# A change to a kernel

A Trainium2 kernel in raw Bass. Each change is traced through the code before it is run; then its result is given, and at the end why.

## The inputs

From the reference program:

~~~python
D_MODEL = 1024
BATCH = 1
SEQ = 256
DEPTH = 1
N_FOX_HEADS = 8
FOX_HEAD_DIM = 64
FOX_WIDTH = N_FOX_HEADS * FOX_HEAD_DIM
N_DIFF_HEADS = 4
DIFF_QK_DIM = 64
DIFF_V_DIM = 2 * DIFF_QK_DIM
DIFF_QK_WIDTH = N_DIFF_HEADS * 2 * DIFF_QK_DIM
DIFF_WIDTH = N_DIFF_HEADS * DIFF_V_DIM
MIX_WIDTH = FOX_WIDTH + DIFF_WIDTH
IN_SIZES = (FOX_WIDTH, FOX_WIDTH, FOX_WIDTH, N_FOX_HEADS,
            DIFF_QK_WIDTH, DIFF_QK_WIDTH, DIFF_WIDTH)
IN_WIDTH = sum(IN_SIZES)
IN_SPLITS = tuple(int(v) for v in np.cumsum(IN_SIZES)[:-1])
ROPE_THETA = 500000.0
ROPE_DIM = DIFF_QK_DIM // 4
D_FF = 2816
FFN_RESIDUAL_WEIGHT = 0.5
Q_BLOCK = 128
RMS_EPS = 1e-6
HG_HEADS = 8
HG_DK = 128
HG_DV = 128
HG_WIDTH = HG_HEADS * HG_DK
HG_CHUNK = 64
AT_HEADS = 8
AT_DH = 128
AT_WIDTH = AT_HEADS * AT_DH
MOBA_BLOCK = 256
MOBA_TOPK = 3
Q_CHUNK = 16
REL_BUCKETS = 32
REL_MAX_DIST = 128
D_FF_2 = -(-8 * D_MODEL // (3 * 256)) * 256
N_BRANCH = 2
NORM_EPS = 1e-6
IN_COLS = sum(IN_SIZES_2)
def setup_inputs(seed=0):
    out = dict(first_inputs(seed))
    for name, value in second_inputs(seed + 1).items():
        if name != "x":
            out[name + "_2"] = value
    return out
def setup_inputs(seed=0):
    import zlib
    import numpy as np
    out = dict(_drawn_inputs(seed))
    spreads = {}
    factors = {'ffn1_post_g': 3.858,
     'mix_post_g': 3.547,
     'fox_forget_b': 8.0,
     'diff_lambda_q1': 8.0,
     'diff_subln_g': 4.626,
     'ffn2_pre_g': 5.476,
     'ffn2_post_g': 7.928,
     'attn_norm_g_2': 5.625,
     'hg_out_norm_g_2': 8.0,
     'q_norm_g_2': 8.0,
     'k_norm_g_2': 8.0,
     'rel_bias_table_2': 5.003,
     'ffn_norm_g_2': 5.363}
    for name, (base, spread) in spreads.items():
        noise = np.random.default_rng([zlib.crc32(name.encode()), seed]).standard_normal(out[name].shape)
        drawn = base * np.exp(spread * noise) if base else spread * noise
        out[name] = __import__('jax').numpy.asarray(drawn.astype(out[name].dtype))
    for name, factor in factors.items():
        out[name] = (out[name] * factor).astype(out[name].dtype)
    return out
~~~

## The kernel

This version passes the check below. Parts that the changes do not touch are left out, as marked.

~~~python
from contextlib import ExitStack
import numpy as np
import concourse.bass as bass
from concourse import mybir
F32 = mybir.dt.float32
F32R = mybir.dt.float32r
BF16 = mybir.dt.bfloat16
U8 = mybir.dt.uint8
ALU = mybir.AluOpType
ACT = mybir.ActivationFunctionType
AX = mybir.AxisListType.X
P = 128
S = 256
TT = S // P
D = 1024
KT = D // P
D_FF = 2816
FC = 256
NC = D_FF // FC
BLK = 512
RING = 3
PIECE = 2048
EPS = 1e-6
LAM_INIT = 0.2
ROPE_THETA = 500000.0
# ... lines 26 to 35 left out
PROJ = 9 * 1024
# ... lines 37 to 50 left out
FILLS = [BY_HALF if u in (T_WOUT, T_WOUT2) else BY_TILE for u in range(9)]
C_ID, C_TRI, C_ONES, C_MASK, C_COS, C_SIN = 0, 128, 256, 384, 512, 528
# ... lines 53 to 58 left out
G_TURN, G_QG, G_KG, G_GAM, G_END = 0, 72, 73, 74, 90
def constants():
# ... lines 61 to 66 left out
    inv = np.float32(ROPE_THETA) ** (-np.arange(0, 16, 2, dtype=np.float32) / np.float32(16))
# ... lines 68 to 84 left out
def build(nc, x_d, wg_d, wu_d, wd_d, win_d, wout_d, win2_d, whg_d, wat_d, wout2_d,
          fixed_d, rows_d, post_d, rel_d, level_d, hot_d, out_d, row_d, skew_d):
    with ExitStack() as ctx:
        def sb(name, shape, dt=F32):
            return ctx.enter_context(nc.sbuf_tensor(name, shape, dt))
        def sem(name):
            return ctx.enter_context(nc.semaphore(name))
        x = sb("x", [P, TT, D])
        raw = sb("raw", [P, RING, PIECE])
        whi = sb("whi", [P, RING, PIECE], F32R)
        wlo = sb("wlo", [P, RING, PIECE], F32R)
        act_hi = sb("act_hi", [P, KT, S], F32R)
        act_lo = sb("act_lo", [P, KT, S], F32R)
        rows = sb("rows", [P, R_END])
        fixed = sb("fixed", [P, C_END + G_END])
        cst, cols = fixed[:, 0:C_END], fixed[:, C_END:C_END + G_END]
        level = sb("level", [P, len(LEVELS), P], U8)
        hot = sb("hot", [REL_BUCKETS, S])
        rel = sb("rel", [REL_BUCKETS, 8])
        id16 = sb("id16", [P, P], BF16)
        mask16 = sb("mask16", [P, P], BF16)
        xs = sb("xs", [P, TT, D])
        tmp = sb("tmp", [P, 2, BLK])
        junk = sb("junk", [P, D], BF16)
        post = sb("post", [P, D])
        with nc.sbuf_tensor("proj_rounded", [P, TT, PROJ], F32R) as proj_rounded:
            pass
        proj = sb("proj", [P, TT, PROJ])
        fgw = sb("fgw", [P, KT, 8])
        fgw_hi = sb("fgw_hi", [P, KT, 8], F32R)
        fgw_lo = sb("fgw_lo", [P, KT, 8], F32R)
        lf = sb("lf", [P, 5, TT, 8])
        lb = sb("lb", [P, 8, 8])
        lam = sb("lam", [P, 8])
        sums = sb("sums", [P, 60])
# ... lines 120 to 125 stand in the diff
        den = sb("den", [P, 4])
# ... lines 127 to 132 stand in the diff
        q_sb = sb("att_q", [P, 2, S])
        k_sb = sb("att_k", [P, 2, S])
        e_sb = sb("att_e", [P, 2, 3 * P])
        pT_sb = sb("att_pT", [P, 2, 3 * P])
        dec_sb = sb("att_dec", [P, 2, 3 * P])
        qd_sb = dec_sb[:, :, :].rearrange("p a n -> p (a n)")[:, 0:2 * S].rearrange("p (a n) -> p a n", a=2)
        acc = ctx.enter_context(nc.psum_tensor("acc", [P, TT, 2, BLK], F32))
        gu = ctx.enter_context(nc.psum_tensor("gu", [P, TT, BLK], F32))
        tp = ctx.enter_context(nc.psum_tensor("tp", [P, 2, BLK], F32))
        def block_banks(g):
            b = g - 6
            if b < 6:
                return [gu, acc[:, 0, :, :], acc[:, 1, :, :], tp, acc[:, 0, :, :], tp][g] if b < 0 else \
                    [gu, acc[:, 0, :, :], acc[:, 1, :, :]][b % 3]
            return [gu, tp][b % 2] if b < 14 else [acc[:, 0, :, :], tp][b % 2]
        FORMER = {4: 1, 5: 3, 9: 6, 10: 7, 11: 8, 12: 9, 14: 12, 15: 13, 16: 14, 17: 15, 18: 16, 19: 17, 21: 19, 22: 20, 23: 21}
        def heads(ap, n):
            return ap.rearrange("p (h n) -> p h n", h=n)
        idn = cst[:, C_ID:C_ID + P]
        tri = cst[:, C_TRI:C_TRI + P]
        ones = cst[:, C_ONES:C_ONES + P]
        x_in = [sem(f"x_in{t}") for t in range(TT)]
        head_in, bias_parts_in, tail_in = sem("head_in"), sem("bias_parts_in"), sem("tail_in")
        raw_in = [sem(f"raw_in{s}") for s in range(RING)]
        hi_ready, lo_ready, piece_used = sem("hi_ready"), sem("lo_ready"), sem("piece_used")
        row_product, row_copied, row_padded = sem("row_product"), sem("row_copied"), sem("row_padded")
        row_out, rows_spread, bias_in, post_in = sem("row_out"), sem("rows_spread"), sem("bias_in"), sem("post_in")
        dve_setup, act_setup = sem("dve_setup"), sem("act_setup")
        src_ready, turn_full, turn_scaled = sem("src_ready"), sem("turn_full"), sem("turn_scaled")
        act_hi_ready, act_lo_ready = sem("act_hi_ready"), sem("act_lo_ready")
# ... lines 163 to 168 stand in the diff
        gate_rows, gate_copied = sem("gate_rows"), sem("gate_copied")
        gate_product, gate_abs, gate_log = sem("gate_product"), sem("gate_abs"), sem("gate_log")
        log_f_ready, decay_sum, aug_ready, padded = (
            sem("log_f_ready"), sem("decay_sum"), sem("aug_ready"), sem("padded"))
        lb_in, lb_exp, lam_in, lam_exp = sem("lb_in"), sem("lb_exp"), sem("lam_in"), sem("lam_exp")
        roped, moba_normed = sem("roped"), sem("moba_normed")
        qkT_full, qT_ready, kT_ready = sem("qkT_full"), sem("qT_ready"), sem("kT_ready")
        scores_done, logits_ready = sem("scores_done"), sem("logits_ready")
        max_found, nmax_ready, exp_done = sem("max_found"), sem("nmax_ready"), sem("exp_done")
        rden_ready, lam_scaled, other_scaled = sem("rden_ready"), sem("lam_scaled"), sem("other_scaled")
        pT_full, pT_a, pT_d, pv_done, o_out = sem("pT_full"), sem("pT_a"), sem("pT_d"), sem("pv_done"), sem("o_out")
        hg_sig, hg_turned, hg_q_turned, hg_f, hg_q0 = (
            sem("hg_sig"), sem("hg_turned"), sem("hg_q_turned"), sem("hg_f"), sem("hg_q0"))
        hg_q, hg_k, hg_tot, hg_prod, hg_copied = (
            sem("hg_q"), sem("hg_k"), sem("hg_tot"), sem("hg_prod"), sem("hg_copied"))
        hg_cross, hg_o, hg_gate, hg_out = sem("hg_cross"), sem("hg_o"), sem("hg_gate"), sem("hg_out")
        merge_gates, merged = sem("merge_gates"), sem("merged")
        out_in = sem("out_in")
        block = ctx.enter_context(nc.Block())
        def landed(k, r):
            return 32 * (k // RING + 1) + 32 * r
        turned = acc[:, 1, :, :]
        def late(p):
            return (tp if p in (5, 7) else gu)[:, 0, :]
        def early(p):
            return (tp if p in (5, 7) else gu)[:, 1, 0:S]
        def o_bank(p):
            return acc[:, 0, p % 2, :] if 4 <= p < 8 else gu[:, 0, :]
# ... lines 197 to 210 left out
        def win_place(b, t):
            if b < 2:
                return heads(proj[:, t, b * 8 * AUG:(b + 1) * 8 * AUG], 8)[:, :, 0:64]
            return proj[:, t, FV + (b - 2) * BLK:FV + (b - 1) * BLK]
        def fill_bank(u, i):
            if u == T_WOUT and i < 2:
                return acc[:, 0, i, :]
            return {T_WHG: acc[:, 1, :, :], T_WAT: gu, T_WOUT2: gu}.get(u, tp)[:, i % 2, :]
        def turned_place(u, t, h):
            if u in (T_WHG, T_WOUT2):
                return [heads(proj_rounded[:, t, col + h * BLK:col + (h + 1) * BLK], 4) for col in (HF, HG)]
            return [a[:, 4 * h:4 * h + 4, t * P:(t + 1) * P] for a in (act_hi, act_lo)]
# ... lines 223 to 228 stand in the diff
        norms = []
        for name in ("pre0", "post0", "pre1", "diff", "post1", "pre2", "post2", "pre3", "moba_q", "moba_k", "hg",
                     "pre4"):
            if name == "diff":
                norms.append((name, 0, 2, 8, 1 / 128))
            elif name in ("moba_q", "moba_k"):
                norms += [(name, t, (26 if name == "moba_q" else 42) + 8 * t, 8, 1 / 128) for t in range(TT)]
            else:
                norms += [(name, t, 10 + 8 * t, 8, 1 / 128) if name == "hg" else
                          (name, t, t + (POST if name[:4] == "post" else 0), 1, 1 / D) for t in range(TT)]
        def norm_n(name, t=0):
            return [(m, a) for m, a, *_ in norms].index((name, t)) + 1
# ... lines 241 to 245 left out
        def tot_of(n, t):
# ... lines 247 to 250 left out
            at = 512 - (1024 >> (n - 1))
            return post[:, t * 512 + at:t * 512 + at + (1024 >> n)]
        @block.sync
        def _(sp):
            def load(k, r, parts):
                if k >= RING:
                    sp.wait_ge(lo_ready, k - RING + 1 + 3 * r)
                for dst, src in parts:
                    sp.dma_start(dst, src).then_inc(raw_in[k % RING], 16)
            def gate_up(f, k, r, c, j):
                dst = raw[:, k % RING, :].rearrange("p (k n) -> p k n", k=4)
                load(k, r, [(dst[:, :, w * FC:(w + 1) * FC],
                             m.rearrange("(k p) n -> p k n", p=P)[:, 4 * j:4 * j + 4, bass.ds(c * FC, FC)])
                            for w, m in enumerate((wg_d[f], wu_d[f]))])
            def down(f, k, r, c):
                dst = raw[:, k % RING, :].rearrange("p (k n) -> p k n", k=2)
                load(k, r, [(dst[:, w, :], wd_d[f][bass.ds(c * FC + w * P, P), :]) for w in range(2)])
# ... lines 268 to 280 left out
            def wide(w, k, r, col, j):
                dst = raw[:, k % RING, :].rearrange("p (k n) -> p k n", k=4)
                src = w.rearrange("(k p) n -> p k n", p=P)
                load(k, r, [(dst[:, 2 * a:2 * a + 2, :], src[:, 4 * j + 2 * a:4 * j + 2 * a + 2, bass.ds(col, BLK)])
                            for a in range(2)])
# ... lines 286 to 292 left out
            def post_gain(m):
                if m:
                    sp.wait_ge(x_ready, TT * m)
                else:
                    sp.wait_ge(dve_setup, 1)
                sp.dma_start(post[:, :], post_d[m:m + 1, :].to_broadcast([P, D])).then_inc(post_in, 16)
# ... lines 299 to 312 left out
            for t in range(TT):
                sp.wait_ge(x_ready, 4 * TT + t + 1)
# ... lines 315 to 317 left out
        def _(pe):
# ... lines 319 to 322 left out
            def half(k, r, banks, j, t, u=None, tiles=range(4)):
                if t == 0 and tiles[0] == 0:
                    pe.wait_ge(lo_ready, k + 1 + 3 * r)
                w_hi = whi[:, k % RING, :].rearrange("p (k n) -> p k n", k=4)
                w_lo = wlo[:, k % RING, :].rearrange("p (k n) -> p k n", k=4)
                for a in tiles:
                    f = 4 * j + a
                    hi, lo = (place[:, a, :] for place in turned_place(u, t, j))
                    mm = three(banks[:, t, :], hi, lo,
                               w_hi[:, a, :], w_lo[:, a, :], start=(f == 0), stop=(f == KT - 1))
                if t and tiles[-1] == 3:
                    mm.then_inc(piece_used, 1)
                return mm
            def wide(k, r, banks, j):
                half(k, r, banks, j, 0)
                half(k, r, banks, j, 1)
# ... lines 339 to 347 left out
            def fill(u, i, src):
# ... lines 349 to 352 left out
                for a in range(4):
                    mm = pe.transpose(fill_bank(u, i)[:, a * P:(a + 1) * P], src(t, 4 * h + a), idn)
# ... lines 355 to 360 left out
            def turn_x(u, t):
                if u == T_FFN1:
                    pe.wait_ge(x_in[t], 16)
                else:
                    pe.wait_ge(x_ready, TT * X_TURNS.index(u) - TT + t + 1)
                fills(u, lambda t, k: x[:, t, k * P:(k + 1) * P], 2 * t, 2 * t + 1)
            def start_block(u, n0, banks, meanwhile=lambda: None):
                turn_x(u, 0)
                meanwhile()
                filled(u, 1)
                half(n0, 0, banks, 0, 0)
                turn_x(u, 1)
                filled(u, 2)
                mm = half(n0 + 1, 0, banks, 1, 0)
                if u in (T_FFN1, T_FFN2, T_FFN3):
                    mm.then_inc(gu_first, 1)
                filled(u, 3)
                half(n0, 0, banks, 0, 1)
                filled(u, 4)
                half(n0 + 1, 0, banks, 1, 1)
            def from_proj(col):
# ... lines 382 to 421 stand in the diff
                step(n0 + 2, 0, 1, True)
# ... lines 423 to 445 stand in the diff
                for n in range(2):
                    for h in range(1 if kind == 1 else 2):
                        for t in range(TT):
                            if kind == 0:
                                src = proj[:, t, ((FQ, FK)[n] + (2 * i + h) * AUG):((FQ, FK)[n] + (2 * i + h + 1) * AUG)]
                            else:
                                col = (DQ, DK)[n] + i * P if kind == 1 else (AQ, AK)[n] + i * S + h * P
                                src = proj[:, t, col:col + P]
                            mm = pe.transpose(turned[0:src.shape[1], n, h * S + t * P:h * S + (t + 1) * P], src, idn)
                mm.then_inc(qkT_full, 1)
            def scores(p):
# ... lines 457 to 462 left out
                for h in range(2):
                    q = (qd_sb if kind == 1 else q_sb)[0:rows_used, h, :]
                    k = k_sb[0:rows_used, 0 if kind == 1 else h, :]
                    lt, el = late(p)[:, h * S:(h + 1) * S], early(p)[:, h * P:(h + 1) * P]
                    mm = pe.matmul(lt, q[:, P:S], k, start=True, stop=kind == 2)
                    if kind < 2:
                        mm = pe.matmul(lt[:, P:S], id16[:, :], mask16[:, :], start=False, stop=True)
# ... lines 470 to 575 left out
            def bias_rows():
                pe.wait_ge(bias_parts_in, 16 * 2)
                pe.matmul(acc[0:8, 0, 0, 0:S], rel[:, :], hot[:, :], start=True, stop=True).then_inc(row_product, 1)
# ... lines 579 to 582 left out
            for f in range(KT):
                hi, lo = act_hi[:, f, :], act_lo[:, f, :]
# ... lines 585 to 599 left out
            pe.matmul(tp[:, 1, 8:16], tri, f[1], start=False, stop=True).then_inc(decay_sum, 1)
# ... lines 601 to 623 left out
            for t in range(TT):
                for b in range(2):
                    mm = half(N_WOUT + 2 + b, 0, acc[:, :, b, :], 1, t)
                if t == 0:
                    mm.then_inc(acc_first, 1)
# ... lines 629 to 701 left out
            for t in range(TT):
                for b in range(2):
                    mm = half(N_WOUT2 + 2 + b, 0, acc[:, :, b, :], 1, t, T_WOUT2)
                if t == 0:
                    mm.then_inc(acc_first, 1)
# ... lines 707 to 709 left out
        def _(act):
            def hi(k, r=0):
                act.wait_ge(raw_in[k % RING], landed(k, r))
                if k >= RING:
                    act.wait_ge(piece_used, k - RING + 1 + 3 * r)
                act.activation(whi[:, k % RING, :], raw[:, k % RING, :], ACT.Copy).then_inc(hi_ready, 1)
            def fills(u, *which):
                if u in TURN_AFTER:
                    act.wait_ge(piece_used, TURN_AFTER[u])
# ... lines 719 to 723 left out
            def x_sums(m, t):
                if m:
                    act.wait_ge(x_ready, TT * (m - 1) + t + 1)
                else:
                    act.wait_ge(x_in[t], 16)
                if m or t:
                    act.wait_ge(row_sums, row_n(f"pre{m}", t) - 1)
                act.activation(junk[:, :], x[:, t, :], ACT.Square, accum_out=sums[:, t:t + 1]).then_inc(row_sums, 1)
            def acc_ready(j, t):
                if t == 0:
                    act.wait_ge(acc_first, j + 1)
                else:
                    act.wait_ge(piece_used, ACC_AFTER[j])
            def acc_sums(m, t):
                acc_ready(m, t)
                act.wait_ge(row_sums, row_n(f"post{m}", t) - 1)
                act.activation(junk[:, :], acc[:, t, :, :].rearrange("p b n -> p (b n)"), ACT.Square,
                               accum_out=sums[:, POST + t:POST + t + 1]).then_inc(row_sums, 1)
            def norms_between(m, u, n1):
                if m in (0, 1, 2):
                    acc_sums(m, 0)
                hi(n1 + 1)
                if m in (0, 1, 2):
                    acc_sums(m, 1)
                fills(u, 0, 1)
                x_sums(m + 1, 0)
                hi(n1 + 2)
                fills(u, 2, 3)
# ... lines 752 to 803 stand in the diff
                act.activation(dst, heads(src, 8) if len(dst.shape) == 3 else src, ACT.Copy, scale=rstd[:, 0:1])\
                   .then_inc(evac_a, 1)
            def block_out(n0, g0, h):
                j = h // 2
                if h % 2 and j % 2:
                    b = j // 2
                    evac(g0 + b, n0 + j + 1, win_place(b, 0) if g0 == 0 else proj[:, 0, b * BLK:(b + 1) * BLK])
            def next_hi(n0, g0, h):
                if h % 2:
                    hi(n0 + h // 2 + RING)
            def after(n0, g0, h):
                block_out(n0, g0, h)
                next_hi(n0, g0, h)
            def q_out(p):
                act.wait_ge(qkT_full, p + 1)
                if p // 4 == 1:
                    act.activation(qd_sb[0:64, 0, :], turned[0:64, 0, 0:S], ACT.Copy, scale=FOX_SCALE)
                    act.activation(qd_sb[64:P, 1, :], turned[64:P, 0, 0:S], ACT.Copy, scale=FOX_SCALE).then_inc(qT_ready, 1)
                else:
                    r = AUG if p < 4 else P
                    act.activation(q_sb[0:r, :, :], heads(turned[0:r, 0, :], 2), ACT.Copy,
                                   scale=FOX_SCALE if p < 4 else cols[:, G_QG:G_QG + 1]).then_inc(qT_ready, 1)
            def exps(p):
# ... lines 827 to 831 left out
                for h in range(2):
# ... lines 833 to 836 left out
                    last = act.activation(e_sb[:, h, S:3 * P], el, ACT.Exp, bias=nmx[:, n + 2 + h:n + 3 + h],
                                          accum_out=den[:, 2 + h:3 + h])
                last.then_inc(exp_done, 1)
            def weights_out(p):
# ... lines 841 to 843 left out
                act.activation(pT_sb[:, 0, :], turned[:, 0, 0:3 * P], ACT.Copy).then_inc(pT_a, 1)
# ... lines 845 to 889 left out
            act.activation(proj[0:8, 0, 0:S], acc[0:8, 0, 0, 0:S], ACT.Copy).then_inc(row_copied, 1)
# ... lines 891 to 894 left out
            act.activation(fgw_hi[:, :, :], fgw[:, :, :], ACT.Copy).then_inc(act_setup, 1)
            ffn(0, N_FFN1)
            act.wait_ge(row_out, 16)
            act.dma_start(skew_d.rearrange("(p h n) -> p h n", p=P, h=8),
                          row_d.rearrange("(o h) n -> o h n", o=1).to_broadcast([P, 8, TOEP])).then_inc(rows_spread, 16)
            hi(N_WIN)
            norms_between(0, T_WIN, N_WIN)
            act.wait_ge(rstd_ready, norm_n("pre1", 0))
# ... lines 903 to 931 left out
            act.wait_ge(rstd_ready, norm_n("pre3", 0))
# ... lines 933 to 940 left out
            for t in range(TT):
                act.activation(xs[:, t, :], proj[:, t, HF:HF + D], ACT.Sigmoid)
                act.activation(proj[:, t, HF:HF + D], proj[:, t, HF:HF + D], ACT.Sigmoid, scale=-1.0)
                act.activation(proj[:, t, HQ:HQ + D], proj[:, t, HQ:HQ + D], ACT.Copy, scale=HG_SCALE).then_inc(hg_sig, 1)
# ... lines 945 to 1010 left out
        def _(pool):
            steps = [0]
            def link(ins):
                steps[0] += 1
                ins.then_inc(pool_step, 1)
                pool.wait_ge(pool_step, steps[0])
            def norm(name, tile=None):
                for m, t, col, n, inv in norms:
                    if m != name or tile not in (None, t):
                        continue
                    if name[:2] in ("pr", "po"):
# ... lines 1022 to 1030 stand in the diff
                ins = pool.tensor_tensor(wlo[:, k % RING, s], raw[:, k % RING, s], whi[:, k % RING, s].bitcast(F32),
                                         ALU.subtract)
                if b:
                    ins.then_inc(lo_ready, 1)
                else:
                    link(ins)
            def norms_between(m, n1):
                if m < 3:
                    norm(f"post{m}", 0)
                pool.wait_ge(lo_ready, n1 + 1)
                rest_of(n1 + 1, 0)
                if m < 3:
                    norm(f"post{m}", 1)
                rest_of(n1 + 1, 1)
                norm(f"pre{m + 1}")
            link(pool.memset(mhalf[:, :], -0.5))
# ... lines 1047 to 1051 left out
            pool.dma_start(rows[:, :], rows_d.to_broadcast([P, R_END])).then_inc(tail_in, 16)
            pool.dma_start(post[:, 0:len(LEVELS) * P], level_d).then_inc(tail_in, 16)
            norm("pre0")
# ... lines 1055 to 1070 left out
            pool.wait_ge(lo_ready, N_WOUT + 2)
# ... lines 1072 to 1076 left out
            for n in range(2, len(LEVELS) + 2):
# ... lines 1078 to 1080 left out
                for t in range(TT if n <= len(LEVELS) else 1):
# ... lines 1082 to 1085 left out
                    pool.tensor_tensor(k, k, tot.to_broadcast([P, D // (2 * m), m]), ALU.mult).then_inc(hg_k, 1)
            norm("moba_k")
            for t in range(TT):
                v = heads(proj[:, t, AK:AK + D], 8)
                ins = pool.tensor_tensor(v, v, per(rstd[:, 42 + 8 * t:50 + 8 * t], P), ALU.mult)
# ... lines 1091 to 1100 left out
        def _(dve):
            steps = [0]
            def link(ins):
                steps[0] += 1
                ins.then_inc(dve_step, 1)
                dve.wait_ge(dve_step, steps[0])
            def lo(k, r=0):
                dve.wait_ge(hi_ready, k + 1 + 3 * r)
                dve.tensor_tensor(wlo[:, k % RING, :], raw[:, k % RING, :], whi[:, k % RING, :].bitcast(F32),
                                  ALU.subtract).then_inc(lo_ready, 1)
            def fills(u, *which):
                for first in which[::2]:
                    for i in (first, first + 1):
# ... lines 1114 to 1117 left out
                        at = G_TURN + 8 * u + 4 * FILLS[u][i][1]
                        dve.tensor_tensor(heads(tmp[:, f % 2, :], 4), heads(fill_bank(u, i), 4),
                                          per(cols[:, at:at + 4], P), ALU.mult).then_inc(turn_scaled, 1)
                    for i in (first, first + 1):
                        f = turn_n(u) + i
                        dve.wait_ge(act_hi_ready, f + 1)
                        hi, rest = turned_place(u, *FILLS[u][i])
                        dve.tensor_tensor(rest, heads(tmp[:, f % 2, :], 4), hi.bitcast(F32), ALU.subtract)\
                           .then_inc(act_lo_ready, 1)
            def postnorm(m, t):
                dve.wait_ge(rstd_ready, norm_n(f"post{m}", t))
                if t:
                    dve.wait_ge(piece_used, ACC_AFTER[m])
                else:
# ... lines 1132 to 1138 stand in the diff
            def residual(j, t):
                if t == 0:
# ... lines 1141 to 1148 stand in the diff
                fills(u, 0, 1)
                step(m, 1)
                fills(u, 2, 3)
                dve.wait_ge(lo_ready, n1 + 2)
# ... lines 1153 to 1189 stand in the diff
                dve.tensor_scalar(dst, heads(src, 8) if len(dst.shape) == 3 else src, rstd[:, 1:2], None, ALU.mult)\
                   .then_inc(evac_d, 1)
            def block_out(n0, g0, h):
                j = h // 2
                if h % 2 and j % 2:
                    b = j // 2
                    evac(g0 + b, n0 + j + 1, win_place(b, 1) if g0 == 0 else proj[:, 1, b * BLK:(b + 1) * BLK])
            def next_lo(n0, g0, h):
                j = h // 2
                if h % 2:
                    lo(n0 + j + RING)
            def after(n0, g0, h):
                block_out(n0, g0, h)
                next_lo(n0, g0, h)
            def k_out(p):
                dve.wait_ge(qkT_full, p + 1)
                if p // 4 == 1:
                    dve.tensor_copy(k_sb[:, 0, :], turned[:, 1, 0:S]).then_inc(kT_ready, 1)
                elif p < 4:
                    dve.tensor_copy(k_sb[0:AUG, :, :], heads(turned[0:AUG, 1, :], 2)).then_inc(kT_ready, 1)
                else:
                    dve.tensor_scalar(k_sb[:, :, :], heads(turned[:, 1, :], 2), cols[:, G_KG:G_KG + 1], None, ALU.mult)\
                       .then_inc(kT_ready, 1)
            def maxima(p):
                dve.wait_ge(scores_done, p + 1)
                lt, el = heads(late(p), 2), heads(early(p), 2)
                if p >= 8:
# ... lines 1217 to 1223 left out
                    dve.scalar_tensor_tensor(out=dst[:, :, S:3 * P], in0=el, scalar=MOBA_SCALE, in1=b[1],
                                             op0=ALU.mult, op1=ALU.add).then_inc(logits_ready, 1)
# ... lines 1226 to 1246 left out
            def output(p):
# ... lines 1248 to 1258 left out
                for t in range(TT):
                    for h in range(1 if kind == 1 else 2):
                        r = rden[:, n + (0 if t else 2) + h:n + (0 if t else 2) + h + 1]
                        col = (MIX + i * P + 64 * h, MIX + BLK + i * P, AQ + i * S + h * P)[kind]
                        if kind == 1:
                            ins = dve.scalar_tensor_tensor(out=proj[:, t, col:col + P], in0=o[0][t], scalar=r,
# ... lines 1265 to 1308 left out
            dve.memset(proj[0:8, 0, S:TOEP], MASKED).then_inc(row_padded, 1)
# ... lines 1310 to 1320 left out
            dve.tensor_tensor(fgw_lo[:, :, :], fgw[:, :, :], fgw_hi[:, :, :].bitcast(F32), ALU.subtract).then_inc(dve_setup, 1)
# ... lines 1322 to 1326 left out
            dve.wait_ge(rstd_ready, norm_n("pre1", 1))
# ... lines 1328 to 1331 left out
            dve.tensor_copy(tmp[0:8, 1, 0:S], tp[0:8, 0, 0:S]).then_inc(gate_copied, 1)
            g0, g1 = cols[:, G_GAM:G_GAM + 8], cols[:, G_GAM + 8:G_GAM + 16]
            link(dve.tensor_tensor(lb[:, 0, :], g0, g1, ALU.max))
            dve.tensor_tensor(lb[:, 1, :], g0, lb[:, 0, :], ALU.subtract)
            dve.tensor_tensor(lb[:, 2, :], g1, lb[:, 0, :], ALU.subtract).then_inc(lb_in, 1)
# ... lines 1337 to 1342 left out
            for t in range(TT):
                ins = dve.scalar_tensor_tensor(out=lf[:, 0, t, :], in0=tp[:, 0, 8 * t:8 * t + 8], scalar=rstd[:, t:t + 1],
# ... lines 1345 to 1357 left out
            dve.scalar_tensor_tensor(out=lf[:, 4, :, :], in0=lf[:, 0, :, :], scalar=0.0, in1=lf[:, 3, :, :],
                                     op0=ALU.min, op1=ALU.subtract).then_inc(log_f_ready, 1)
# ... lines 1360 to 1377 left out
            dve.wait_ge(rstd_ready, norm_n("diff"))
            for t in range(TT):
                d = heads(proj[:, t, MIX + BLK:MIX + 2 * BLK], 4)
                dve.tensor_tensor(d, d, per(rstd[:, 2 + 4 * t:6 + 4 * t], P), ALU.mult).then_inc(src_ready, 1)
            fills(T_WOUT, 2, 3)
            dve.wait_ge(lo_ready, N_WOUT + 3)
# ... lines 1384 to 1389 left out
            dve.wait_ge(rstd_ready, norm_n("pre3", 1))
# ... lines 1391 to 1399 left out
            for t in range(TT):
# ... lines 1401 to 1405 left out
                dve.tensor_tensor(f, f, per(lb[:, 6, :], P), ALU.add).then_inc(hg_f, 1)
# ... lines 1407 to 1432 left out
            def diag(n, t):
# ... lines 1434 to 1436 left out
                if n == 0:
                    ins = dve.tensor_tensor(dst, src, idn.rearrange("p (o n) -> p o n", o=1).to_broadcast([P, 8, P]), ALU.mult)
# ... lines 1439 to 1441 left out
            def square_sums(name, t):
                dve.wait_ge(head_squares, head_n(name, t))
                at = {"moba_q": 26, "moba_k": 42, "hg": 10}[name] + 8 * t
                dve.tensor_reduce(sums[:, at:at + 8], heads(xs[:, t, :], 8), AX, ALU.add).then_inc(head_sums, 1)
# ... lines 1446 to 1457 left out
            for t in range(TT):
                dve.wait_ge(rstd_ready, norm_n("moba_q", t))
                v = heads(proj[:, t, AQ:AQ + D], 8)
                ins = dve.tensor_tensor(v, v, per(rstd[:, 26 + 8 * t:34 + 8 * t], P), ALU.mult)
# ... lines 1462 to 1465 left out
            for t in range(TT):
                dve.wait_ge(rstd_ready, norm_n("hg", t))
                dve.tensor_tensor(heads(proj[:, t, HQ:HQ + D], 8), heads(acc[:, t, :, :].rearrange("p b n -> p (b n)"), 8),
                                  per(rstd[:, 10 + 8 * t:18 + 8 * t], P), ALU.mult).then_inc(hg_out, 1)
# ... lines 1470 to 1488 left out
            def merge_hg(b):
                dve.wait_ge(piece_used, N_WHG + 2 + 2 * b)
                dve.wait_ge(merge_gates, TT)
                for t in range(TT):
                    total, gate = (proj[:, t, col + b * BLK:col + (b + 1) * BLK] for col in (HI, G0))
                    dve.tensor_tensor(total, acc[:, t, b, :], gate, ALU.mult).then_inc(merged, 1)
            def merge_at(b):
                dve.wait_ge(piece_used, N_WAT + 2 + 2 * b)
# ... lines 1497 to 1500 left out
                dve.tensor_tensor(total, total, gate, ALU.add).then_inc(src_ready, 1)
# ... lines 1502 to 1531 left out
        return np.repeat(of(name, P, 1), times, axis=1)
# ... lines 1533 to 1570 left out
~~~

## The check

Each version is built for the chip and then run in the instruction-level simulator with its race detector on. The run must end, and the outputs must be finite and agree with the reference within bounds. A version can fail by a data race, a semaphore race, a deadlock, NaN or inf, wrong values, a read of memory that it has not written, or a refusal by the build. The simulator fills memory that was never written with NaN and refuses most reads of bytes that still belong to an earlier tile. The race detector takes semaphore waits and drains, with what follows from them, as order. Queue order serves between TensorE's matmuls and transposes, except in the row-tile case below; on another engine it does not order a compute instruction's write after an earlier compute instruction's read, whatever the distance. It also counts as data races, when nothing orders them, two engines on one PSUM bank and 32-partition quadrant, reads included; two matmuls from different row tiles of one tiling mode into one bank and quadrant; and two Pool instructions in which different Q7 cores both read or both write the same 16 partitions, the cores being counted from each operand's start partition. A wait on an engine's compute instruction covers its earlier compute instructions. Most reads of SBUF or PSUM bytes last written under another tensor's name are refused, padding included.

## Change 1, to the kernel above

~~~diff
--- before.py
+++ after.py
@@ -120,6 +120,7 @@
         ms = sb("ms", [P, 32])
         rstd = sb("rstd", [P, 60])
         mhalf = sb("mhalf", [P, 32])
+        rp2 = sb("rp2", [P, TT])
         warm = sb("warm", [P, 3])
         mx = sb("mx", [P, 8])
         nmx = sb("nmx", [P, 8])
@@ -127,6 +128,7 @@
         rden = sb("rden", [P, 12])
         with ExitStack() as ffn_part:
             sil, hid = (ffn_part.enter_context(nc.sbuf_tensor(n, [P, TT, FC], F32)) for n in ("sil", "hid"))
+            rowr = ffn_part.enter_context(nc.sbuf_tensor("rowr", [P, S], F32))
             hT_hi, hT_lo = (ffn_part.enter_context(nc.sbuf_tensor(n, [P, 2, S], F32R)) for n in ("hT_hi", "hT_lo"))
         with nc.sbuf_tensor("hg_attn", [P, 8, 3, P], F32) as attnT:
             pass
@@ -163,6 +165,8 @@
         row_sums, head_squares, head_sums = sem("row_sums"), sem("head_squares"), sem("head_sums")
         rstd_ready, pool_step, dve_step = sem("rstd_ready"), sem("pool_step"), sem("dve_step")
         sil_ready, h_ready, hT_full = sem("sil_ready"), sem("h_ready"), sem("hT_full")
+        gate_full, gate_scaled = sem("gate_full"), sem("gate_scaled")
+        rstd_turned, rowr_ready = sem("rstd_turned"), sem("rowr_ready")
         hT_hi_ready, hT_lo_ready = sem("hT_hi_ready"), sem("hT_lo_ready")
         acc_first, gu_first, x_ready = sem("acc_first"), sem("gu_first"), sem("x_ready")
         evac_a, evac_d = sem("evac_a"), sem("evac_d")
@@ -223,6 +227,8 @@
         X_TURNS = [T_FFN1, T_WIN, T_FFN2, T_WIN2, T_FFN3]
         def last_hT(h, t):
             return h[:, 2 * t:2 * t + 2, P:2 * P]
+        def last_tile(h, a):
+            return h[:, a:a + 3:2, P:2 * P]
         def turn_n(u):
             return 4 * u
         POST = 58
@@ -382,40 +388,60 @@
                 return lambda t, k: proj[:, t, col + k * P:col + (k + 1) * P]
             def ffn(f, n0):
                 h0, h1 = 2 * f * NC, f * (NC + 1)
-                def hidden_to(bank, c, tiles):
+                g0 = 2 * f * (NC - 1)
+                def turn_hidden():
+                    pe.wait_ge(h_ready, h0 + 2)
                     for a in range(2):
-                        for t in tiles:
-                            mm = pe.transpose(tp[:, bank, a * S + t * P:a * S + (t + 1) * P],
+                        for t in range(TT):
+                            mm = pe.transpose(tp[:, 0, a * S + t * P:a * S + (t + 1) * P],
                                               hid[:, t, a * P:(a + 1) * P], idn)
                     mm.then_inc(hT_full, 1)
-                def turn_hidden(c):
-                    pe.wait_ge(h_ready, h0 + 2 + 2 * c)
-                    hidden_to(0, c, range(TT))
-                def down(k, r, hT, first, last, t):
-                    if t == 0:
+                def turn_rstd():
+                    pe.wait_ge(rstd_ready, norm_n(f"pre{2 * f}", 1))
+                    for t in range(TT):
+                        mm = pe.transpose(tp[:, 1, t * P:(t + 1) * P], rstd[:, t:t + 1].to_broadcast([P, P]), idn)
+                    mm.then_inc(rstd_turned, 1)
+                def gate_up(k, r, c, j):
+                    pe.wait_ge(lo_ready, k + 1 + 3 * r)
+                    w_hi = whi[:, k % RING, :].rearrange("p (k n) -> p k n", k=4)
+                    w_lo = wlo[:, k % RING, :].rearrange("p (k n) -> p k n", k=4)
+                    for a in range(2):
+                        if j == 0:
+                            pe.wait_ge(h_ready, h0 + 2 * c - 1 + a)
+                        for m in range(2):
+                            out, at = gu[:, a, m * S:(m + 1) * S], slice(m * FC + a * P, m * FC + (a + 1) * P)
+                            for n in range(4):
+                                x_hi, x_lo = act_hi[:, 4 * j + n, :], act_lo[:, 4 * j + n, :]
+                                first, last = j == 0 and m == 0 and n == 0, j == 1 and n == 3
+                                pe.matmul(out, w_hi[:, n, at], x_hi, start=first, stop=False, skip_group_check=True)
+                                pe.matmul(out, w_hi[:, n, at], x_lo, start=False, stop=False, skip_group_check=True)
+                                mm = pe.matmul(out, w_lo[:, n, at], x_hi, start=False, stop=last, skip_group_check=True)
+                        if j == 1 and a == 0:
+                            mm.then_inc(gate_full, 1)
+                    mm.then_inc(piece_used, 1)
+                def down(k, r, hT, first, last, t, tiles=range(2)):
+                    if t == 0 and tiles[0] == 0:
                         pe.wait_ge(lo_ready, k + 1 + 3 * r)
                     w_hi = whi[:, k % RING, :].rearrange("p (k n) -> p k n", k=2)
                     w_lo = wlo[:, k % RING, :].rearrange("p (k n) -> p k n", k=2)
-                    for a in range(2):
+                    for a in tiles:
                         for b in range(2):
                             mm = three(acc[:, t, b, :], *hT(a, t), w_hi[:, a, b * BLK:(b + 1) * BLK],
                                        w_lo[:, a, b * BLK:(b + 1) * BLK], start=first and a == 0,
                                        stop=last and a == 1)
-                    if t:
+                    if t and tiles[-1] == 1:
                         mm.then_inc(piece_used, 1)
                     return mm
                 def of_step(a, t):
                     return tuple(h[:, a, t * P:(t + 1) * P] for h in (hT_hi, hT_lo))
                 def of_last(a, t):
                     return tuple(last_hT(h, t)[:, a, :] for h in (act_hi, act_lo))
-                def gu_free(c, t):
-                    pe.wait_ge(h_ready, h0 + 2 * c - 1 + t)
                 def step(k, r, c, first):
-                    for t in range(TT):
-                        gu_free(c, t)
-                        half(k, r, gu, 0, t)
-                    turn_hidden(c - 1)
-                    wide(k + 1, r, gu, 1)
+                    gate_up(k, r, c, 0)
+                    if first:
+                        turn_rstd()
+                        turn_hidden()
+                    gate_up(k + 1, r, c, 1)
                     pe.wait_ge(hT_lo_ready, h1 + c)
                     for t in range(TT):
                         down(k + 2, r, of_step, first, False, t)
@@ -423,23 +449,15 @@
                 with pe.Fori(2, NC - 1) as c:
                     step(n0 - 1 + 6, c - 2, c, False)
                 k = n0 + 3 * NC - 4
-                gu_free(NC - 1, 0)
-                half(k, 0, gu, 0, 0)
-                turn_hidden(NC - 2)
-                half(k + 1, 0, gu, 1, 0).then_inc(gu_first, 1)
-                gu_free(NC - 1, 1)
-                half(k, 0, gu, 0, 1)
-                half(k + 1, 0, gu, 1, 1)
+                gate_up(k, 0, NC - 1, 0)
+                gate_up(k + 1, 0, NC - 1, 1)
                 pe.wait_ge(hT_lo_ready, h1 + NC - 1)
-                pe.wait_ge(h_ready, h0 + 2 * NC - 1)
-                hidden_to(0, NC - 1, [0])
                 down(k + 2, 0, of_step, False, False, 0)
-                pe.wait_ge(h_ready, h0 + 2 * NC)
-                hidden_to(1, NC - 1, [1])
-                pe.wait_ge(hT_lo_ready, h1 + NC)
-                down(k + 3, 0, of_last, False, True, 0).then_inc(acc_first, 1)
+                for a in range(2):
+                    pe.wait_ge(hT_lo_ready, h1 + NC + a)
+                    mm = down(k + 3, 0, of_last, False, True, 0, [a])
+                mm.then_inc(acc_first, 1)
                 down(k + 2, 0, of_step, False, False, 1)
-                pe.wait_ge(hT_lo_ready, h1 + NC + 1)
                 down(k + 3, 0, of_last, False, True, 1)
             def turn_qk(p):
                 kind, i = divmod(p, 4)
@@ -752,52 +770,54 @@
                 x_sums(m + 1, 1)
             def ffn(f, n0):
                 h0, h1 = 2 * f * NC, f * (NC + 1)
-                def silu(c, t):
-                    if f or not isinstance(c, int) or c:
-                        act.wait_ge(h_ready, h0 + 2 * c - 1 + t)
+                g0 = 2 * f * (NC - 1)
+                def silu_first(t):
+                    if t == 0:
+                        act.wait_ge(gu_first, f + 1)
+                    else:
+                        act.wait_ge(piece_used, n0 + 2)
+                    if f:
+                        act.wait_ge(h_ready, h0 - 1 + t)
                     act.activation(sil[:, t, :], gu[:, t, 0:FC], ACT.Silu, scale=rstd[:, t:t + 1]).then_inc(sil_ready, 1)
-                def edge_silu(k, c, t):
-                    if t == 0:
-                        act.wait_ge(gu_first, 2 * f + (2 if c else 1))
-                    else:
-                        act.wait_ge(piece_used, k + 1)
-                    silu(c, t)
-                def both(k, r, c):
-                    act.wait_ge(piece_used, k + 1 + 3 * r)
-                    for t in range(TT):
-                        silu(c, t)
-                def hidden(k, r, c):
-                    act.wait_ge(hT_full, h1 + 1 + c)
-                    if k:
-                        act.wait_ge(piece_used, k + 1 + 3 * r)
+                def silu(c, a):
+                    act.wait_ge(gate_scaled, g0 + 2 * c - 1 + a)
+                    act.activation(sil[:, a, :], sil[:, a, :], ACT.Silu).then_inc(sil_ready, 1)
+                def hidden_first():
+                    act.wait_ge(hT_full, f + 1)
                     act.activation(hT_hi[:, :, :], tp[:, 0, :].rearrange("p (a n) -> p a n", a=2), ACT.Copy)\
                        .then_inc(hT_hi_ready, 1)
+                    act.wait_ge(rstd_turned, f + 1)
+                    act.activation(rowr[:, :], tp[:, 1, 0:S], ACT.Copy).then_inc(rowr_ready, 1)
+                def hidden(k, r, c):
+                    act.wait_ge(h_ready, h0 + 2 * c + 2)
+                    act.wait_ge(piece_used, k + 1 + 3 * r)
+                    act.activation(hT_hi[:, :, :], hid[:, :, :], ACT.Copy).then_inc(hT_hi_ready, 1)
                 act.wait_ge(rstd_ready, norm_n(f"pre{2 * f}", 0))
-                edge_silu(n0 + 1, 0, 0)
+                silu_first(0)
                 hi(n0 + 3)
                 act.wait_ge(rstd_ready, norm_n(f"pre{2 * f}", 1))
-                edge_silu(n0 + 1, 0, 1)
+                silu_first(1)
                 hi(n0 + 4)
-                hidden(0, 0, 0)
+                hidden_first()
                 hi(n0 + 5)
-                both(n0 + 3, 0, 1)
+                for a in range(2):
+                    silu(1, a)
                 hi(n0 + 6)
                 hi(n0 + 7)
                 with act.Fori(2, NC - 1) as c:
                     hidden(n0 + 4, c - 2, c - 1)
                     hi(n0 + 8, c - 2)
-                    both(n0 + 6, c - 2, c)
+                    for a in range(2):
+                        silu(c, a)
                     hi(n0 + 9, c - 2)
                     hi(n0 + 10, c - 2)
                 last = n0 + 3 * NC - 1
                 hidden(last - 4, 0, NC - 2)
-                edge_silu(last - 2, NC - 1, 0)
                 hi(last)
-                edge_silu(last - 2, NC - 1, 1)
-                for t in range(TT):
-                    act.wait_ge(hT_full, h1 + NC + t)
-                    act.activation(last_hT(act_hi, t), heads(tp[:, t, :], 2)[:, :, t * P:(t + 1) * P], ACT.Copy)\
-                       .then_inc(hT_hi_ready, 1)
+                for a in range(2):
+                    silu(NC - 1, a)
+                    act.wait_ge(h_ready, h0 + 2 * NC - 1 + a)
+                    act.activation(last_tile(act_hi, a), heads(hid[:, a, :], 2), ACT.Copy).then_inc(hT_hi_ready, 1)
             def evac(g, used, dst):
                 act.wait_ge(piece_used, used)
                 src = block_banks(g)[:, 0, :]
@@ -1022,9 +1042,14 @@
                         pool.wait_ge(row_sums, row_n(name, t))
                     else:
                         pool.wait_ge(head_sums, head_n(name, t))
+                    if name in ("post0", "post2"):
+                        inv = rp2[:, t:t + 1]
                     link(pool.tensor_scalar(ms[:, 0:n], sums[:, col:col + n], inv, EPS, ALU.mult, ALU.add))
                     pool.tensor_tensor(rstd[:, col:col + n], ms[:, 0:n], mhalf[:, 0:n], ALU.pow).then_inc(rstd_ready, 1)
                     pool.wait_ge(rstd_ready, norm_n(name, t))
+                if name in ("pre0", "pre2") and tile in (None, 1):
+                    link(pool.tensor_tensor(rp2[:, :], rstd[:, 0:TT], rstd[:, 0:TT], ALU.mult))
+                    link(pool.tensor_scalar(rp2[:, :], rp2[:, :], 1 / D, None, ALU.mult))
             def rest_of(k, b):
                 pool.wait_ge(hi_ready, k + 1)
                 s = slice(b * PIECE // 2, (b + 1) * PIECE // 2)
@@ -1132,7 +1157,7 @@
                     dve.wait_ge(post_in, 16 * (m + 1))
                 r = rstd[:, POST + t:POST + t + 1]
                 if m != 1:
-                    link(dve.tensor_scalar(r, r, 0.5, None, ALU.mult))
+                    link(dve.tensor_scalar(r, r, rstd[:, t:t + 1], 0.5, ALU.mult, ALU.mult))
                 link(dve.scalar_tensor_tensor(out=xs[:, t, :], in0=acc[:, t, :, :].rearrange("p b n -> p (b n)"), scalar=r,
                                               in1=post[:, :], op0=ALU.mult, op1=ALU.mult))
                 dve.tensor_tensor(x[:, t, :], x[:, t, :], xs[:, t, :], ALU.add).then_inc(x_ready, 1)
@@ -1141,8 +1166,12 @@
                     dve.wait_ge(acc_first, j + 1)
                 else:
                     dve.wait_ge(piece_used, ACC_AFTER[j])
-                dve.tensor_tensor(x[:, t, :], x[:, t, :], acc[:, t, :, :].rearrange("p b n -> p (b n)"), ALU.add)\
-                   .then_inc(x_ready, 1)
+                y = acc[:, t, :, :].rearrange("p b n -> p (b n)")
+                if j == 4:
+                    dve.scalar_tensor_tensor(out=x[:, t, :], in0=y, scalar=rstd[:, t:t + 1], in1=x[:, t, :],
+                                             op0=ALU.mult, op1=ALU.add).then_inc(x_ready, 1)
+                else:
+                    dve.tensor_tensor(x[:, t, :], x[:, t, :], y, ALU.add).then_inc(x_ready, 1)
             def norms_between(m, u, n1):
                 step = residual if m == 3 else postnorm
                 step(m, 0)
@@ -1153,37 +1182,57 @@
                 lo(n1 + 2)
             def ffn(f, n0):
                 h0, h1 = 2 * f * NC, f * (NC + 1)
-                def product(c, t):
-                    dve.wait_ge(sil_ready, h0 + 2 * c + t + 1)
-                    if f or not isinstance(c, int) or c:
-                        dve.wait_ge(hT_full, h1 + c)
-                    dve.scalar_tensor_tensor(out=hid[:, t, :], in0=gu[:, t, FC:2 * FC], scalar=rstd[:, t:t + 1],
-                                             in1=sil[:, t, :], op0=ALU.mult, op1=ALU.mult).then_inc(h_ready, 1)
-                def both(c):
-                    for t in range(TT):
-                        product(c, t)
+                g0 = 2 * f * (NC - 1)
+                def product_first(t):
+                    dve.wait_ge(sil_ready, h0 + t + 1)
+                    if f:
+                        dve.wait_ge(hT_lo_ready, h1 + t)
+                    dve.tensor_tensor(hid[:, t, :], gu[:, t, FC:2 * FC], sil[:, t, :], ALU.mult).then_inc(h_ready, 1)
+                def scale_gate(k, r, c, a):
+                    if a == 0:
+                        dve.wait_ge(gate_full, f * (NC - 1) + c)
+                    else:
+                        dve.wait_ge(piece_used, k + 1 + 3 * r)
+                    dve.tensor_tensor(sil[:, a, :], gu[:, a, 0:S], rowr[:, :], ALU.mult).then_inc(gate_scaled, 1)
+                def product(c, a):
+                    dve.wait_ge(sil_ready, h0 + 2 * c + a + 1)
+                    dve.tensor_tensor(hid[:, a, :], gu[:, a, S:2 * S], sil[:, a, :], ALU.mult).then_inc(h_ready, 1)
+                def hidden_first():
+                    dve.wait_ge(hT_hi_ready, h1 + 1)
+                    dve.tensor_tensor(hT_lo[:, :, :], tp[:, 0, :].rearrange("p (a n) -> p a n", a=2),
+                                      hT_hi[:, :, :].bitcast(F32), ALU.subtract).then_inc(hT_lo_ready, 1)
                 def hidden(c):
                     dve.wait_ge(hT_hi_ready, h1 + 1 + c)
-                    dve.tensor_tensor(hT_lo[:, :, :], tp[:, 0, :].rearrange("p (a n) -> p a n", a=2),
-                                      hT_hi[:, :, :].bitcast(F32), ALU.subtract).then_inc(hT_lo_ready, 1)
-                product(0, 0)
+                    dve.tensor_tensor(hT_lo[:, :, :], hid[:, :, :], hT_hi[:, :, :].bitcast(F32), ALU.subtract)\
+                       .then_inc(hT_lo_ready, 1)
+                product_first(0)
                 lo(n0 + 3)
-                product(0, 1)
+                product_first(1)
                 lo(n0 + 4)
-                with dve.Fori(1, NC - 1) as c:
+                hidden_first()
+                lo(n0 + 5)
+                dve.wait_ge(rowr_ready, f + 1)
+                for a in range(2):
+                    scale_gate(n0 + 3, 0, 1, a)
+                    product(1, a)
+                lo(n0 + 6)
+                lo(n0 + 7)
+                with dve.Fori(2, NC - 1) as c:
                     hidden(c - 1)
-                    lo(n0 + 5, c - 1)
-                    both(c)
-                    lo(n0 + 6, c - 1)
-                    lo(n0 + 7, c - 1)
+                    lo(n0 + 8, c - 2)
+                    for a in range(2):
+                        scale_gate(n0 + 6, c - 2, c, a)
+                        product(c, a)
+                    lo(n0 + 9, c - 2)
+                    lo(n0 + 10, c - 2)
                 hidden(NC - 2)
-                product(NC - 1, 0)
                 lo(n0 + 3 * NC - 1)
-                product(NC - 1, 1)
-                for t in range(TT):
-                    dve.wait_ge(hT_hi_ready, h1 + NC + t)
-                    dve.tensor_tensor(last_hT(act_lo, t), heads(tp[:, t, :], 2)[:, :, t * P:(t + 1) * P],
-                                      last_hT(act_hi, t).bitcast(F32), ALU.subtract).then_inc(hT_lo_ready, 1)
+                for a in range(2):
+                    scale_gate(n0 + 3 * NC - 3, 0, NC - 1, a)
+                    product(NC - 1, a)
+                    dve.wait_ge(hT_hi_ready, h1 + NC + a)
+                    dve.tensor_tensor(last_tile(act_lo, a), heads(hid[:, a, :], 2), last_tile(act_hi, a).bitcast(F32),
+                                      ALU.subtract).then_inc(hT_lo_ready, 1)
             def evac(g, used, dst):
                 dve.wait_ge(piece_used, used)
                 src = block_banks(g)[:, 1, :]
~~~

### Trace

1. Hunks in order.
 - Allocations: `rp2` [P,2]. `rowr` [P,256] goes between `hid` and `hT_hi` in the overlaid ffn region.
 - Semaphores: `gate_full`, `gate_scaled`, `rstd_turned`, `rowr_ready`.
 - Helper: `last_tile`, act tiles a and a+2, columns 128 to 255.
 - PE ffn: steps c≥1 use weights as stationary and write transposed gate/up into `gu[:, a, :]`. One `turn_hidden` and one `turn_rstd` per ffn use `tp` banks 0 and 1. The tail `down` is split by a.
 - ACT ffn: `silu_first`, in-place `silu`, `hidden_first`, `hidden`, tail copies to `act_hi`.
 - Pool: `rp2` as the inv of post0 and post2, computed after pre0 and pre2.
 - DVE postnorm and residual: factor `rstd[:, t]`.
 - DVE ffn: `product_first`, `scale_gate`, `product`, `hidden_first`, `hidden`, tail.

2. Space. The ffn region grows from 8192 to 9216 bytes. The attention tensors over it take 2048+2048+3072+3072+3072 = 13312, so the peak there does not move. `rp2` adds 8 bytes. The whole sum needs `R_END`, which is left out, so it cannot be formed.

3. Do the gate_up accumulation flags work? In bank a, `first` is true only at j=0, m=0, n=0. The Trainium skill's PSUM page says a first matmul clears the bits of the whole bank over the quadrants written, and a later matmul without the flag overwrites where the bit is clear. So m=1 at columns 256 to 511 overwrites and then adds, and j=1 adds in both halves. Output [128,256], stationary [128,128] and moving [128,256] agree.

4. Can PE overwrite gu while it is read? For c=1, a=0 the wait is h_ready ≥ h0+1, which is `product_first(0)`; a=1 waits h0+2. At c=5: h0+9 and h0+10, `product(4,0)` and `product(4,1)`. At c=10: h0+19 and h0+20. Reads of bank 0 begin after `gate_full`, when PE has only bank 1 left to write. Closed by `pe.wait_ge(h_ready, h0 + 2 * c - 1 + a)`.

5. Counts of the gate semaphores, NC=11. `gate_full` gains one per step c=1..10; DVE waits f*10+c. `gate_scaled` gains two per step; ACT waits g0+2c-1+a, giving g0+1 at c=1 and g0+20 at c=10, a=1. `piece_used` for a=1: n0+4 at c=1 (piece n0+3), n0+7 at c=2, n0+3·11-2 = n0+31 at c=10, matching the last gate_up piece n0+30. All agree.

6. Does `scale_gate(c+1, a)` overwrite `sil` before `product(c, a)` has read it on DVE? Queue order does not serve, but gate_full of step c+1 follows PE's wait on h_ready for `product(c,0)`, and the piece_used wait follows the one for `product(c,1)`. For `hid`: `product(c)` waits sil_ready, ACT's silu waited gate_scaled, and that increment covers `hidden(c-1)`, earlier on DVE. ACT's own read of `hid` was awaited there through hT_hi_ready.

7. `hT_hi` and `hT_lo` reuse. `hidden(n0+4, c-2, c-1)` waits piece_used n0+5 at c=2, so down piece n0+4 has been consumed; at the tail last-4 = n0+28 is step 9's down. PE had waited hT_lo_ready before that down, so DVE's reads are over too.

8. `turn_rstd`: an fp32 transpose of rstd broadcast along the free dimension puts rstd[token] in every partition of `tp` bank 1. The fills' readers of that bank are over: start_block's `filled(u, 4)` precedes, though the body of `filled` is left out. ACT reads after rstd_turned, DVE waits rowr_ready. `rowr` is fully written under its own name in each ffn.

9. Tail. `last_tile` for a=0 writes tiles 0 and 2, for a=1 tiles 1 and 3; `of_last(a,t)` reads tile 2t+a, the same. Tiles 0 to 3 were last read in the j=0 half, which precedes gate_full, so no reader remains.

10. Norm arithmetic. Up is no longer scaled, so y is short by rstd. `rp2` = rstd²/D restores the mean square, postnorm multiplies by rstd·0.5, and residual j=4 by rstd. Pool overwrites `rstd[:, t]` for pre1 only after row_sums of x, which follows x_ready from the postnorm that read it. Closed.

11. hT_lo_ready over one ffn: `hidden_first` 1; loop c=2..9 gives 8; `hidden(9)` 1; tail 2; total 12 = NC+1. So h1=12 at f=1 is exactly the count at the end of ffn 0.

12. What does `product_first` then wait for? `if f: dve.wait_ge(hT_lo_ready, h1 + t)`. For f=0 it is skipped. For f=1, t=0 the wait is 12, already met. For t=1 it is 13. Who makes the thirteenth increment? In printed code only DVE does, and the next is `hidden_first` of f=1, which stands after `product_first(1)` and `lo(n0 + 4)` in the same DVE stream.

13. Could something else reach 13? PE and ACT only wait on this semaphore in the printed lines, and the exact waits h1+c of every ffn leave no room for a stray increment. Moreover `hidden_first` needs hT_hi_ready, which needs hT_full, which needs h_ready ≥ h0+2 from `product_first(1)` itself. DVE waits for its own later instruction, whatever the timing.

14. Other initial waits. `silu_first` at f=1 waits h_ready h0-1+t, that is 21 and 22, both reached in ffn 0 (22 products). `gu_first` f+1 matches one increment per start_block of an ffn. ffn 0 itself chains without a cycle: hi(n0+5) needs piece n0+2 used, hi(n0+7) needs the first down, and both precede their users.

15. Weighing. Steps 3 to 10 found no fault in ffn 0 or the norms. Step 12 is certain on every schedule: at the second ffn DVE is expected to stop at hT_lo_ready ≥ 13 and the rest with it. The unseen SBUF total is the only rival and is small. The forecast is a hang.

Verdict before the run: it deadlocks (chance of passing: 3 in 100).

### Result

The version deadlocked.

~~~text
DeadlockException: Deadlock detected!
simulate(): machine quiescent with 48 timeline(s) still parked — deadlock:
  core 0 I-1854: parked on SemWait { wait: SyncWait { sync_type: semaphore, id: 132, ant_name: Some("h_ready"), wait_mode: sem_ge_imm, wait_value: Some(24), wait_reg: None }, receive_overhead_ns: 29 }
  core 0 I-1871: parked on DeviceA
~~~

## Trying a fix

Step 12 found this fault. The printed h_ready ≥ 24 is h0+2 at f=1, the PE wait before `gate_up` a=1, which `product_first(1)` should satisfy; the second parked line is cut. Both tiles need only h1, which covers every earlier read of `hid`.

~~~diff
--- before.py
+++ after.py
@@ -1187,5 +1187,5 @@
                     dve.wait_ge(sil_ready, h0 + t + 1)
                     if f:
-                        dve.wait_ge(hT_lo_ready, h1 + t)
+                        dve.wait_ge(hT_lo_ready, h1)
                     dve.tensor_tensor(hid[:, t, :], gu[:, t, FC:2 * FC], sil[:, t, :], ALU.mult).then_inc(h_ready, 1)
                 def scale_gate(k, r, c, a):
~~~

One ffn makes 1+8+1+2 = 12 increments of hT_lo_ready, so h1 is met at 12 for f=1 and 24 for f=2. Those increments follow the tail reads of `hid` on DVE, and on ACT through hT_hi_ready. No count or byte changes. A hidden race between the overlaid attention bytes and the shifted `rowr` or `hT_hi` remains possible in the later ffns, but PE, ACT and Pool waits likely order it. Chance of passing: 87 in 100.

The patched version passed the check.

The run confirms, in the simulator and not on a chip, that the patch cures the fault and that the forecast's likely order over the reused bytes holds. Nothing of the change is given up. The kept wait adds no order: `sil_ready` already follows the former ffn's last `hT_lo_ready`, through ACT's `gu_first` or `piece_used` wait and PE. No other printed wait has this slip.

## Why change 1 failed

A queue may not wait for a count that only its own later instruction can supply; every increment of `hT_lo_ready` is DVE's. Before the change, `product(0, t)` waited `hT_full` for `h1 + c`, which is h1 for both tiles, and PE supplied that count. The change moved the wait to DVE's own semaphore and put t for c. Such a wait hangs on a chip as well; the code settles it.

The trace in hindsight. Step 12 decided it, with 11 supplying the count of 12 per ffn and 13 closing the cycle through `hT_full` and `h_ready`. The first result settles that ffn 0 does not hang before this point. Step 8 leaned on the left-out body of `filled`, and step 2 could not form the sum; the patched version, with the same allocations, passed and answers the latter for the build.

One clause of step 13 is wrong without harm: "PE and ACT only wait on this semaphore in the printed lines". No printed ACT line names `hT_lo_ready`; the waits on it are PE's and DVE's own, and the conclusion that only DVE raises it stands.

To carry over. When a wait is moved to another semaphore, or a semaphore's increments are regrouped, in a block that runs once per index, count the increments over one run and evaluate each wait guarded by `if f:` at the second run, for every loop value: `h1 + t` with t=1 asks for an increment that only a later instruction of the same queue makes.
